# A change to a kernel

A Trainium2 kernel in raw Bass. Each change is traced through the code before it is run; then its result is given, and at the end why.

## The inputs

From the reference program:

~~~python
D_MODEL = 1024
BATCH = 1
SEQ = 512
DEPTH = 1
DEC_BATCH = 8
DEC_SEQ = 4
PAST_LEN = 1024
PAGE_SIZE = 128
HEAD_DIM = 64
N_HEADS = (D_MODEL // 2) // HEAD_DIM
H_KV = 2
GROUP = N_HEADS // H_KV
CMP_BLOCK = 32
CMP_STRIDE = 16
CMP_HIDDEN = 2 * HEAD_DIM
SEL_BLOCK = 64
TOP_N = 16
WINDOW = 512
D_CONV = D_MODEL // 2
CONV_WIDTH = 3
D_FF = 128 * ((8 * D_MODEL // 3 + 127) // 128)
N_BUCKETS = 32
MAX_DISTANCE = 128
Q_BLOCK = 64
N_SUB = 3
EPS = 1e-6
NEG_INF = -1e9
FORCE_BONUS = 1e3
IN_SIZES = (N_HEADS * HEAD_DIM, 2 * H_KV * HEAD_DIM, 2 * H_KV * HEAD_DIM, 2 * H_KV * HEAD_DIM,
            3 * N_HEADS, D_CONV, D_CONV, D_CONV, 2 * D_MODEL)
IN_WIDTH = sum(IN_SIZES)
kernel_name = "nsa_shortconv_macaron_adaln_step"
_drawn_inputs = setup_inputs
def setup_inputs(seed: int = 0) -> dict:
    key = jax.random.key(seed)
    ks = iter(jax.random.split(key, 32))
    nrm = lambda shape, scale: jax.random.normal(next(ks), shape, jnp.float32) * scale
    n_pages = PAST_LEN // PAGE_SIZE
    n_used = DEC_BATCH * n_pages
    n_phys = n_used + max(1, n_used // 4)
    win_buf = min(WINDOW, PAST_LEN)
    kv_row = (2, H_KV, HEAD_DIM)
    inputs = {
        "x_prompt": nrm((BATCH, SEQ, D_MODEL), 1.0),
        "x_sample": nrm((DEC_BATCH, DEC_SEQ, D_MODEL), 1.0),
        "cache_kv_cmp": nrm((DEPTH, n_phys, PAGE_SIZE) + kv_row, 1.0),
        "cache_kv_sel": nrm((DEPTH, n_phys, PAGE_SIZE) + kv_row, 1.0),
        "state_kv_win": nrm((DEPTH, DEC_BATCH, win_buf) + kv_row, 1.0),
        "state_conv": nrm((DEPTH, DEC_BATCH, CONV_WIDTH - 1, D_CONV), 1.0),
        "page_table": jax.random.permutation(next(ks), n_phys)[:n_used].reshape(DEC_BATCH, n_pages).astype(jnp.int32),
        "c_prompt": nrm((BATCH, D_MODEL), 1.0),
        "c_sample": nrm((DEC_BATCH, D_MODEL), 1.0),
        "w_ada": nrm((DEPTH, D_MODEL, N_SUB * 3 * D_MODEL), 0.5 * D_MODEL ** -0.5),
        "b_ada": nrm((DEPTH, N_SUB * 3 * D_MODEL), 0.02),
        "g_norm": 1.0 + nrm((DEPTH, N_SUB, D_MODEL), 0.05),
        "w_ffn1_gu": nrm((DEPTH, D_MODEL, 2 * D_FF), D_MODEL ** -0.5),
        "w_ffn1_down": nrm((DEPTH, D_FF, D_MODEL), D_FF ** -0.5),
        "w_ffn2_gu": nrm((DEPTH, D_MODEL, 2 * D_FF), D_MODEL ** -0.5),
        "w_ffn2_down": nrm((DEPTH, D_FF, D_MODEL), D_FF ** -0.5),
        "w_in": nrm((DEPTH, D_MODEL, IN_WIDTH), D_MODEL ** -0.5),
        "w_cmp1": nrm((DEPTH, 2, CMP_BLOCK, HEAD_DIM, CMP_HIDDEN), (CMP_BLOCK * HEAD_DIM) ** -0.5),
        "w_cmp2": nrm((DEPTH, 2, CMP_HIDDEN, HEAD_DIM), CMP_HIDDEN ** -0.5),
        "pe_cmp": nrm((DEPTH, 2, CMP_BLOCK, HEAD_DIM), 0.1),
        "w_conv": nrm((DEPTH, CONV_WIDTH, D_CONV), CONV_WIDTH ** -0.5),
        "w_nsa_out": nrm((DEPTH, N_HEADS * HEAD_DIM, D_MODEL), (N_HEADS * HEAD_DIM) ** -0.5),
        "w_conv_out": nrm((DEPTH, D_CONV, D_MODEL), D_CONV ** -0.5),
        "w_out": nrm((DEPTH, D_MODEL, D_MODEL), D_MODEL ** -0.5),
        "rel_bias": nrm((N_BUCKETS, N_HEADS), 0.5),
        "g_final": 1.0 + nrm((D_MODEL,), 0.05),
    }
    return inputs
def setup_inputs(seed=0):
    import zlib
    import numpy as np
    out = dict(_drawn_inputs(seed))
    spreads = {}
    factors = {'cache_kv_cmp': 7.028, 'cache_kv_sel': 8.0, 'pe_cmp': 8.0, 'rel_bias': 5.191}
    for name, (base, spread) in spreads.items():
        noise = np.random.default_rng([zlib.crc32(name.encode()), seed]).standard_normal(out[name].shape)
        drawn = base * np.exp(spread * noise) if base else spread * noise
        out[name] = __import__('jax').numpy.asarray(drawn.astype(out[name].dtype))
    for name, factor in factors.items():
        out[name] = (out[name] * factor).astype(out[name].dtype)
    return out
~~~

## The kernel

This version passes the check below. Parts that the changes do not touch are left out, as marked.

~~~python
from contextlib import ExitStack
import numpy as np
import concourse.bass as bass
from concourse import mybir
F32 = mybir.dt.float32
F32R = mybir.dt.float32r
I32 = mybir.dt.int32
ALU = mybir.AluOpType
ACT = mybir.ActivationFunctionType
AX = mybir.AxisListType
P = 128
D = 1024
KD = D // P
TP, NB, SQ = 512, 8, 4
# ... lines 15 to 20 left out
HD, NH, GQ = 64, 8, 4
PAST, PAGE = 1024, 128
NPG = PAST // PAGE
NPHYS = 80
# ... lines 25 to 42 left out
ADA_RING = 4
# ... lines 44 to 97 left out
def build(nc, d):
    with ExitStack() as ctx:
        def sb(stack, name, shape, dt=F32):
            return stack.enter_context(nc.sbuf_tensor(name, shape, dt))
        def sem(name):
            return ctx.enter_context(nc.semaphore(name))
# ... lines 104 to 136 left out
        peb = sb(ctx, "peb", [P, 2])
# ... lines 138 to 151 left out
        ptab = sb(ctx, "ptab", [1, NB * NPG], I32)
# ... lines 153 to 157 left out
        ada0 = sb(s0, "ada0", [P, ADA_RING, 4, 512])
        ch_1 = sb(s0, "ch_1", [P, 2 * NPG, 8, 2, 2, 8])
# ... lines 160 to 162 left out
        next_2 = sb(s0, "next_2", [P, 2 * NPG, 8, 2, 2, 4])
# ... lines 164 to 169 left out
        ch_0 = sb(s0, "ch_0", [P, 2 * NPG, 8, 2, 2, 8])
        sb(s0, "in_use_x", [P, KD * T])
        part0 = sb(s0, "part0", [P, 512])
# ... lines 173 to 178 left out
        next_3 = sb(s1, "next_3", [P, 2 * NPG, 8, 2, 2, 4])
        sb(s1, "in_use_c", [P, 5568])
        next_1 = sb(s1, "next_1", [P, 2 * NPG, 8, 2, 2, 4])
# ... lines 182 to 247 left out
        kv = sb(sc0, "kv", [P, 4, NPG + 4, P])
# ... lines 249 to 280 left out
        PS = ctx.enter_context(nc.psum_tensor("PS", [P, 8, 512], F32))
# ... lines 282 to 289 left out
        def ada_part(g):
            return rinv if g else part0
# ... lines 292 to 298 left out
        def cache_rows(t):
            return ch_0 if t % 2 else ch_1
# ... lines 301 to 306 left out
        PE_BANK, CMP_BANK = 6, 6
# ... lines 308 to 375 left out
        ch_in = [sem(f"ch_in{i}") for i in range(2)]
        ch_second_in = sem("ch_second_in")
        ch_third_in = sem("ch_third_in")
# ... lines 379 to 387 left out
        ada_tile_in = [sem(f"ada_tile_in{k}") for k in range(KD)]
        ada_used = sem("ada_used")
# ... lines 390 to 403 left out
        pe_part = sem("pe_part")
        pe_kept = sem("pe_kept")
        pe_ready = sem("pe_ready")
        pe_copied = sem("pe_copied")
        pre_ready = sem("pre_ready")
# ... lines 409 to 565 left out
        def _(sp_):
            e = sp_
            page_regs = [e.alloc_register(f"page{j}") for j in range(NPG)]
            e.dma_start(ptab[:, :], d["ptab"]).then_inc(ptab_in, 16)
            e.dma_start(w1_0[:, :, :], d["w1"][:, 0]).then_inc(comp_in, 16)
            def ada_rows(g, k):
                if g < ADA_LAST:
                    return d["w_ada"][4 * g:4 * g + 4, :, k, :].rearrange("l p n -> p l n")
# ... lines 574 to 577 left out
            def pages(t, starts=(0, NPG)):
                for j0 in starts:
                    e.load(page_regs, ptab[0:1, 16 * t + j0:16 * t + j0 + NPG])
                    for j in range(NPG):
                        r = e.snap(page_regs[j], min_val=0, max_val=NPHYS - 1)
                        e.dma_start(cache_rows(t)[:, j0 + j].rearrange("p a b c n -> p (a b c n)"),
                                    d["cmp_pages"][bass.ds(r, 1)].rearrange("o p n -> (o p) n")
                                    ).then_inc(ch_third_in if (t, j0) == (1, 0) else ch_in[t % 2], 16)
            def ada_load(x):
                g, k = divmod(KD + x, KD)
                if x == 0:
                    e.wait_ge(flip_ready, NH)
                if x >= ADAS:
# ... lines 591 to 605 stand in the diff
            first_raw(3)
            e.wait_ge(bias_out, 16)
            for hd in range(NH):
                e.dma_start(hank[:, hd, :], bass.AP(tensor=d["F"].tensor, offset=hd * (LA + LW) + 516,
                                                    ap=[[1, P], [1, 512]])).then_inc(hank_in, 16)
            def load(u, src, more=0):
                s = u % RAWS
                n = src.shape[-1] // P
                if u >= RAWS:
                    e.wait_ge(lo_ready, u - RAWS + 1 + more)
                e.dma_start(raw[:, s, 0:n, :].rearrange("p k m -> p (k m)"), src).then_inc(raw_in[s], 16)
            def row(ap, i):
                return ap[bass.ds(i, 1)].rearrange("o p n -> (o p) n")
            def ffn_loads(w_gu, w_dn, ug, ud):
                for u in range(4):
                    load(ug + u, w_gu[u])
                with e.Fori(0, KF // 2 - 1) as i:
                    for j in range(4):
                        load(ug + 4 + j, row(w_gu, 4 * i + 4 + j), 4 * i)
                for j, (k0, n) in enumerate(DOWN_K):
                    load(ud + j, w_dn[0][:, k0 * P:(k0 + n) * P])
                with e.Fori(1, KD) as m:
                    for j, (k0, n) in enumerate(DOWN_K):
                        load(ud + j, row(w_dn, m)[:, k0 * P:(k0 + n) * P], 4 * m)
            def ada3_load(k):
                e.dma_start(ada3(k).rearrange("p (l n) -> p l n", l=4), ada_rows(ADA_MID, k)).then_inc(ada_tile_in[k], 16)
            ADA3_AT = {8: 0, 12: 1, 16: 4, 20: 5, 24: 6}
            for u in range(4, 2 * KF):
                load(U_GU1 + u, d["w_gu1"][u])
# ... lines 635 to 639 left out
            for u in range(4 * KD):
# ... lines 641 to 644 left out
                load(U_DN1 + u, d["w_dn1"][u // 4][:, k0 * P:(k0 + n) * P])
            fd = d["F"].tensor
            L = LA + LW
            def attention_bias():
                e.wait_ge(u_lo, 2 * KD)
                e.wait_ge(mods_ready, 3)
                for b in range(4):
                    r0 = 32 * b
                    e.dma_start(bsel[r0:r0 + 32, :], bass.AP(tensor=fd, offset=0, ap=[[L, NH], [1, SQ], [1, PAST]])
                                ).then_inc(att_bias_in, 16)
                    e.dma_start(bwin[r0:r0 + 32, :], bass.AP(tensor=fd, offset=LA, ap=[[L, NH], [1, SQ], [1, WIN]])
                                ).then_inc(att_bias_in, 16)
                    e.dma_start(bnew0[r0:r0 + 32, :], bass.AP(tensor=fd, offset=PAST, ap=[[L, NH], [1, SQ], [1, SQ]])
                                ).then_inc(att_bias_in, 16)
            def cached_window(hb, v):
                for b in range(4):
                    e.dma_start(kv[:, b, NPG:NPG + 4, :], d["win_tiles"][v, 4 * hb + b]).then_inc(kv_in[0], 16)
            def cached_pages(hb, v, part, rows=range(4)):
                for b in rows:
                    j0 = (4 * hb + b) * NPG + 4 * part
                    e.load(page_regs[0:4], ptab[0:1, j0:j0 + 4])
                    for j in range(4):
                        r = e.snap(page_regs[j], min_val=0, max_val=NPHYS - 1)
                        e.dma_start(kv[:, b, 4 * part + j, :],
                                    d["sel_pages"][v][bass.ds(r, 1)].rearrange("o p n -> (o p) n")
                                    ).then_inc(kv_in[1 + part], 16)
            for n in range(23):
                load(U_WIN + n, d["w_in"][WIN_BLOCK[n]])
# ... lines 673 to 694 left out
                elif n == 12:
                    e.wait_ge(gate_out, 16)
                    for hb in range(2):
                        for b in range(4):
                            for br in range(3):
                                e.dma_start(gs[32 * b:32 * b + 32, hb, br:br + 1],
                                            bass.AP(tensor=d["gscr"].tensor, offset=br * NH * TS + SQ * (4 * hb + b),
# ... lines 702 to 712 left out
            for m in range(KD):
                load(U_CO + m, d["w_co"][m])
# ... lines 715 to 729 left out
            for x in range(2 * KD):
                load(U_MG + x, d["w_in"][23 + x])
                if x >= KD:
                    e.dma_start(d["win_old"][x - KD], d["win_src"][x - KD]).then_inc(win_sent, 16)
            def ada4_load(k):
                e.dma_start(ada4(k), ada_rows(ADA_LAST, k)).then_inc(ada_tile_in[k], 16)
            for m in range(KD):
                load(U_NSA + m, d["w_no"][m])
# ... lines 738 to 742 left out
            for m in range(KD):
                load(U_OUT + m, d["w_out"][m])
# ... lines 745 to 761 left out
        def _(e):
# ... lines 763 to 769 left out
            def add_taps(p):
                e.wait_ge(taps_copied, p)
                e.tensor_tensor(taps[:, 0:2, :], taps[:, 0:2, :], taps[:, 2:3, :].broadcast_to([P, 2, P]), ALU.add
                                ).then_inc(taps_added, 1)
            def sum_squares(n):
                e.memset(ssq[:, :], 0.0).then_inc(ssq_ready, 1)
                if n == 0:
                    e.wait_ge(x_in[0], 16)
                    for k in range(4):
                        e.wait_ge(ssq_ready, 1 + k)
# ... lines 780 to 785 stand in the diff
                        e.wait_ge(h_ready, (0, 0, KD, 2 * KD + 2)[n] + 1 + k)
                    e.wait_ge(ssq_ready, 8 * n + (n == 3) + 1 + k)
                    e.tensor_tensor(sq[:, :], h[:, bass.ds(k, 1), :].rearrange("p o t -> p (o t)"),
                                    h[:, bass.ds(k, 1), :].rearrange("p o t -> p (o t)"), ALU.mult).then_inc(sq_ready, 1)
                    e.wait_ge(sq_ready, 7 * n + (n == 3) + 1 + k)
                    e.tensor_tensor(ssq[:, :], ssq[:, :], sq[:, :], ALU.add).then_inc(ssq_ready, 1)
                if n == 2:
                    e.wait_ge(sq_ready, 20)
# ... lines 794 to 808 left out
            for n in range(4):
# ... lines 810 to 815 left out
                        e.tensor_tensor(mB(m), mB(m), sgB[:, m % 2, :], ALU.add).then_inc(mb_ready, 1)
                    e.wait_ge(mb_ready, KD)
                    e.wait_ge(p_pv, TR0[-1])
                    e.memset(csil4[:, :, :], 0.0).then_inc(csil4_zero, 1)
                    for m in range(KD - 2):
                        e.wait_ge(psum_free, O_NSA + m + 1)
                        e.tensor_tensor(work(m), work(m), mB(m), ALU.add).then_inc(m_ready, 1)
                if n > 0:
# ... lines 824 to 830 stand in the diff
                        add_taps(p)
                if n == 3:
                    e.wait_ge(ssq_ready, 8 * n + 9)
                    e.wait_ge(sq_last, 5)
                    e.tensor_tensor(ssq[:, 0:HT], ssq[:, 0:HT], rinv[:, 0:HT], ALU.add).then_inc(end_added, 1)
                if n < 3:
                    e.wait_ge(mods_ready, n + 1)
                    modulate_samples(n)
                if n == 0:
                    for p in range(6, 8):
                        add_taps(p)
                if n == 1:
                    e.wait_ge(psum_free, O_WIN + 22)
                    e.tensor_copy(conv_st[:, 0:CONV_S].rearrange("p (c b q) -> p c b q", c=KC, b=NB),
                                  fulls[:, :, :, 2:2 + SQ]).then_inc(conv_packed, 1)
                    e.tensor_copy(conv_st[:, CONV_S:CONV_END].rearrange("p (c j) -> p c j", c=KC),
                                  fullp[:, :, TP:TP + 2]).then_inc(conv_packed, 1)
        @block.scalar
        def _(e):
            e.dma_start(cs[:, :, :], d["cT"]).then_inc(cond_in, 16)
# ... lines 851 to 873 stand in the diff
                    e.wait_ge(pe_copied, 1)
                elif t:
                    e.wait_ge(cmp_ready, t)
                e.wait_ge(pre_ready, p + 1)
                if p == 0:
                    pre = PS[:, 4, 1:257].rearrange("p (g b n) -> p g b n", g=2, b=2)
                    for g in range(2):
                        ins = e.activation(hid[:, c, g, :, 0:NC], pre[:, g, :, 0:NC],
                                           ACT.Gelu_apprx_tanh, bias=peb[:, c:c + 1])
                    ins.then_inc(hid_ready, 1)
                    return
# ... lines 885 to 890 stand in the diff
                    ins = e.activation(hid[:, c, :, :, odd:odd + 2 * n - 1:2].rearrange("p g b n -> p (g b) n"),
                                       taps[:, odd, :].rearrange("p (x n) -> p x n", x=4)[:, :, 0:n],
                                       ACT.Gelu_apprx_tanh, bias=peb[:, c:c + 1])
                ins.then_inc(hid_ready, 1)
            def split(u, more=0, nk=None):
                n = nk or unit_k(u)
                e.wait_ge(raw_in[u % RAWS], 16 * (u // RAWS + 1) + 4 * more)
                if u >= SPLITS:
                    e.wait_ge(unit_used, u - SPLITS + 1 + more)
                e.activation(wh[:, u % SPLITS, 0:n, :], raw[:, u % RAWS, 0:n, :], ACT.Copy).then_inc(hi_ready, 1)
            def split_first(u):
# ... lines 902 to 904 left out
                e.activation(wh[:, u % SPLITS, 0:n, :], raw[:, u % RAWS, 0:n, :], ACT.Copy).then_inc(hi_half, 1)
            def split_second(u):
                n = unit_k(u) // 2
                e.wait_ge(unit_used, u - SPLITS + 1)
                e.activation(wh[:, u % SPLITS, n:2 * n, :], raw[:, u % RAWS, n:2 * n, :], ACT.Copy).then_inc(hi_ready, 1)
# ... lines 910 to 915 left out
            def norm(n, hi=None):
# ... lines 917 to 920 left out
                def rounded(k):
                    e.wait_ge(nt_mod, 8 * n + k + 1)
                    e.wait_ge(ns_mod, 8 * n + k + 1)
                    if n == 1:
                        e.activation(hi[:, k, :], work(k), ACT.Copy).then_inc(u_hi, 1)
                    else:
                        e.activation(x_rounded(k, 0), halves(normed(n, k)), ACT.Copy).then_inc(u_hi, 1)
# ... lines 928 to 938 left out
            def split_ahead(u):
                e.wait_ge(raw_in[u % RAWS], 16 * (u // RAWS + 1))
                e.wait_ge(unit_used, U_OUT)
                e.activation(wh_ahead[:, u - U_GU2, :, :], raw[:, u % RAWS, :, :], ACT.Copy).then_inc(hi_ready, 1)
            def norm_halves():
# ... lines 944 to 958 left out
                def rounded(a, k):
# ... lines 960 to 962 left out
                    e.activation(X[:, x_set(k, a), 0, k % 4, :], normed(2, k)[:, side(a)], ACT.Copy).then_inc(u_hi, 1)
# ... lines 964 to 986 left out
                e.activation(wh[:, u % SPLITS, :, :], raw[:, u % RAWS, :, :], ACT.Copy).then_inc(hi_ready, 1)
            def hi(ug, n, i, j):
# ... lines 989 to 999 left out
                ins = e.activation(half_slot(wh, ug, q), operand(ug, i, j), ACT.Copy)
# ... lines 1001 to 1004 left out
            def copied(n, i, j, dst):
                wait_used(e, (U_GU1, U_GU2)[n], n, i, j)
                e.activation(dst, triple(i, 0), ACT.Copy).then_inc(st_copied, 1)
            def token_hi(n, name):
                e.wait_ge(t_made, 4 * n + MADE.index(name) + 1)
                e.activation(X[:, SETS[name], 0], Xf[:, SETS[name], 1], ACT.Copy).then_inc(t_hi, 1)
            def hidden_hi(fi, og):
                e.wait_ge(psum_free, og + 2 * fi + 2)
                e.activation(hidden(fi), hx[:, fi, :], ACT.Copy).then_inc(hid_hi, 1)
# ... lines 1014 to 1019 left out
            def gate_units(ug, ud, og, n):
# ... lines 1021 to 1042 left out
                for i in range(1, STEPS):
# ... lines 1044 to 1050 left out
                    for fi in ROUND_AT.get(f, []):
                        if n == 0 and fi == 6:
                            e.wait_ge(ada_used, ADA_GROUPS * KD)
# ... lines 1054 to 1066 left out
                e.activation(wh[:, ud % SPLITS, 0:unit_k(ud), :], raw[:, ud % RAWS, 0:unit_k(ud), :], ACT.Copy
# ... lines 1068 to 1075 left out
            def down(ud):
# ... lines 1077 to 1082 left out
                for j, (k0, n) in enumerate(DOWN_K):
                    e.wait_ge(raw_in[(last + j) % RAWS], 16 * ((last + j) // RAWS + 1))
                    e.activation(wh_end[:, k0:k0 + n, :], raw[:, (last + j) % RAWS, 0:n, :], ACT.Copy
# ... lines 1086 to 1095 left out
                    e.wait_ge(ms_ready, a + 5)
                    factors = root5[:, 0:3] if a else rinv[:, part]
                    e.activation(factors, factors, ACT.Sqrt).then_inc(root_ready, 1)
            def down1():
                for u in range(4 * KD):
                    split(U_DN1 + u + 2)
            e.wait_ge(ch_second_in, 16 * NPG)
            e.wait_ge(ch_third_in, 16 * NPG)
# ... lines 1104 to 1123 stand in the diff
            split(1)
            norm(0)
            cache_hidden(6)
            cache_hidden(7)
            split_first(U_GU1 + 2)
            gate_units(U_GU1, U_DN1, O_GU1, 0)
            down1()
            norm(1, uh2)
            def s_turned(hb, k):
                if (k, hb) == (6, 1):
                    e.wait_ge(v_used, 1)
                for q in (2 * (k - 6), 2 * (k - 6) + 1):
                    e.wait_ge(s_work, S_ITEMS * hb + 5 + q + 1)
                    bank = PS[:, turned_bank(q), :].rearrange("p (a r) -> p a r", a=4)
                    if q < 3:
                        e.activation(pT[:, 4 * q:4 * q + 4, :], bank, ACT.Copy).then_inc(s_free, 1)
                    else:
                        e.activation(pT[0:TS, 12:14, :], bank[0:TS, 0:2, :], ACT.Copy)
                        e.activation(pT[0:NC, 14, :], bank[0:NC, 2, :], ACT.Copy).then_inc(s_free, 1)
# ... lines 1143 to 1147 left out
            def s_summed(hb):
                e.wait_ge(v_used, hb + 1)
                e.activation(sx[:, :], PS[:, S_BANK, 0:P], ACT.Copy).then_inc(s_sum, 1)
            def s_output(hb):
                e.wait_ge(s_out, hb + 1)
                for g in range(2):
                    for q in range(SQ):
                        ins = e.activation(sample_o(oh, g, hb, q), sample_psum(g, hb, q), ACT.Copy)
# ... lines 1156 to 1165 left out
            for n in range(23):
# ... lines 1167 to 1170 left out
                if n == N_GATE:
# ... lines 1172 to 1174 left out
                    for q in range(SQ):
                        ins = e.activation(grev[:, :, SQ - 1 - q],
                                           gT[:, TP:T].rearrange("p (b q) -> p b q", b=NB)[:, :, q], ACT.Copy)
                    ins.then_inc(grev_ready, 1)
                if n == 12:
                    e.wait_ge(prep_ready, 1)
                    for c in range(2):
                        e.activation(hidp[:, c, :, 0:NCP],
                                     PS[:, PREP_BANK, P * c + 1:P * c + 65].rearrange("p (g n) -> p g n", g=2)[:, :, 0:NCP],
                                     ACT.Gelu_apprx_tanh, bias=peb[:, c:c + 1]).then_inc(hidp_ready, 1)
                if n >= 13 and (n - 13) % 3 == 0:
                    e.wait_ge(psum_free, O_WIN + n + 1)
                    e.activation(yh[:, (n - 13) // 3, :], tmp[:, 1, :], ACT.Copy).then_inc(y_hi, 1)
                for step in SAMPLE_AT.get(n, []):
                    s_step(*step)
            def last_pages(b):
                if b == 0:
                    e.wait_ge(s_work, S_ITEMS + 4)
                j0 = (4 + b) * NPG + 4
                e.load(page_regs_a[0:4], ptab[0:1, j0:j0 + 4])
                for j in range(4):
                    r = e.snap(page_regs_a[j], min_val=0, max_val=NPHYS - 1)
                    e.dma_start(kv[:, b, 4 + j, :], d["sel_pages"][1][bass.ds(r, 1)].rearrange("o p n -> (o p) n")
# ... lines 1198 to 1231 left out
            def p_output(j):
                i = JOBS[j][0]
                e.wait_ge(p_pv, TR0[j + 1])
                e.activation(oh[:, :, P * i:P * i + P], prompt_psum(), ACT.Copy).then_inc(po_hi, 1)
            def p_turned(j, t):
# ... lines 1237 to 1242 left out
                e.activation(pTp[0:n, tr % 2, :], PS[0:n, TURN_BANK[tr % 2], :], ACT.Copy).then_inc(p_trc, 1)
# ... lines 1244 to 1272 left out
            for m in range(KD + 1):
                if m < KD:
                    split(U_NSA + m + 2)
                if m:
                    e.wait_ge(m_ready, m)
                    e.activation(mh[:, m - 1, :], work(m - 1), ACT.Copy).then_inc(m_hi, 1)
# ... lines 1279 to 1292 left out
        def _(e):
# ... lines 1294 to 1302 left out
            def keep_part(g):
                n = ada_columns(g)
                e.wait_ge(ada_used, KD * (g + 1))
                if g:
                    e.wait_ge(ada_turned, g)
                e.tensor_copy(ada_part(g)[:, 0:n], PS[:, ada_bank(g), 0:n]).then_inc(part_copied, 1)
# ... lines 1309 to 1323 left out
            def half_gate(n):
                at_n = mods[:, 24 * n + 16:24 * n + 24, :]
                return e.tensor_scalar(at_n, at_n, 0.5, None, ALU.mult)
            def turn_bias(hd):
                e.wait_ge(flip_ready, hd + 1)
                e.tensor_copy(toep[:, hd, :], PS[:, FLIP_BANK[hd % 2], :]).then_inc(flip_copied, 1)
            def cache_keys(t):
                e.wait_ge(cmp_ready, t + 1)
# ... lines 1332 to 1354 stand in the diff
                y = next_rows(t)[:, :, :, c].rearrange("p j l g n -> p (j l) g n")
                last = 15 * 8
                e.tensor_tensor(y[:, :, :, 0:3], x[:, :, :, 1:4, 0], x[:, :, :, 0:3, 1], ALU.subtract)
                e.tensor_tensor(y[:, 0:last, :, 3], x[:, 8:16 * 8, :, 0, 0], x[:, 0:last, :, 3, 1], ALU.subtract)
                e.tensor_tensor(y[:, last:16 * 8, :, 3], x[:, last:16 * 8, :, 3, 0],
                                x[:, last:16 * 8, :, 3, 1], ALU.subtract).then_inc(next_made, 1)
                e.wait_ge(next_made, p)
                e.tensor_tensor(x[:, :, :, :, 0], x[:, :, :, :, 0], x[:, :, :, :, 1], ALU.subtract).then_inc(folded, 1)
            def lo(u, more=0, nk=None):
                n = nk or unit_k(u)
                e.wait_ge(hi_ready, u + 1 + more)
                e.tensor_tensor(wl[:, u % SPLITS, 0:n, :], raw[:, u % RAWS, 0:n, :], f(wh[:, u % SPLITS, 0:n, :]),
                                ALU.subtract).then_inc(lo_ready, 1)
# ... lines 1368 to 1392 left out
            def norm(n, hi=None, low=None):
                def scaled(k):
                    if k == 0:
                        e.tensor_tensor(normed(n, k)[:, 0:HT], h[:, k, 0:HT], rinv_psum(n)[:, 0, :], ALU.mult)
                        e.wait_ge(spread_ready, 2 * n + 2)
                        e.tensor_tensor(normed(n, k)[:, HT:T], h[:, k, HT:T], rinv_psum(n)[:, 1, :], ALU.mult
                                        ).then_inc(nt_ready, 1)
                    else:
                        e.tensor_tensor(halves(normed(n, k)), halves(h[:, k, :]), rinv_psum(n), ALU.mult
# ... lines 1402 to 1425 stand in the diff
                            e.wait_ge(u_lo, 8 * n + k)
                        scaled(k + 3)
                    e.wait_ge(u_hi, 8 * n + k + 1)
                    if n == 1:
                        e.tensor_tensor(low[:, k, :], work(k), f(hi[:, k, :]), ALU.subtract).then_inc(u_lo, 1)
                    else:
                        e.tensor_tensor(x_rounded(k, 1), halves(normed(n, k)), f(x_rounded(k, 0)), ALU.subtract
                                        ).then_inc(u_lo, 1)
                if n == 0:
                    cache_keys(2)
                lo_first((U_GU1, U_WIN, U_GU2)[n] + 2)
                e.wait_ge(u_lo, 8 * n + KD)
            def residual(m, more, gate, slot, of, n):
                at = slice(m, m + 1) if isinstance(more, int) else bass.ds(more + m, 1)
                gat = slice(gate + m, gate + m + 1) if isinstance(more, int) else bass.ds(more + m + gate, 1)
# ... lines 1441 to 1453 left out
            def norm_halves():
# ... lines 1455 to 1514 left out
                lo(U_GU2 + 2)
            def at(base, i, step):
                return slice(base, base + 1) if isinstance(i, int) else bass.ds(step * i + base, 1)
# ... lines 1518 to 1559 left out
            def first_layer(u):
# ... lines 1561 to 1564 left out
                if x == 0 and 1 <= g < ADA_GROUPS:
                    keep_part(g)
# ... lines 1567 to 1569 left out
            def gate_units(ug, ud, og, n, nn):
# ... lines 1571 to 1605 left out
                lo(ug + 3)
# ... lines 1607 to 1611 left out
                if n == 0:
                    cache_keys(3)
# ... lines 1614 to 1677 left out
                lo(ud)
# ... lines 1679 to 1682 left out
                lo(ud + 1)
# ... lines 1684 to 1688 left out
            def down1():
                for u in range(4 * KD):
                    if u < 4 * KD - 1:
                        lo(U_DN1 + u + 2)
# ... lines 1693 to 1695 left out
                lo(U_DN1 + 4 * KD + 1)
            def down(ud, od, gate, n_):
                with e.Fori(0, KD // 2 - 1) as i:
                    for m in range(2):
                        for j in range(4):
                            lo(ud + 4 * m + j + 2, 8 * i)
# ... lines 1702 to 1704 left out
                lo(last - 2)
                lo(last - 1)
# ... lines 1707 to 1712 left out
            def end_norm(od, gate):
# ... lines 1714 to 1750 left out
                e.tensor_scalar(r3, PS[:, 5, 0:3], 1.0 / D, EPS, ALU.mult, ALU.add).then_inc(ms_ready, 1)
                e.wait_ge(root_ready, 6)
                e.reciprocal(r3, r3).then_inc(rinv_ready, 1)
                e.wait_ge(rinv_ready, 6)
                e.tensor_tensor(rinv[:, HT:HT + 2 * P].rearrange("p (t q) -> p t q", t=2),
                                ident.unsqueeze(1).broadcast_to([P, 2, P]),
                                r3[:, 0:2].unsqueeze(2).broadcast_to([P, 2, P]), ALU.mult)
                e.tensor_scalar(rinv[:, HT + 2 * P:T], ident[:, 3 * P - HT:P], r3[:, 2:3], None, ALU.mult
                                ).then_inc(diag_ready, 1)
# ... lines 1760 to 1766 stand in the diff
            e.tensor_tensor(rinv[:, :], normed(0, 4), normed(0, 5), ALU.add).then_inc(x_sum, 1)
            for k in (6, 7):
                e.wait_ge(x_sq, k - 3)
                e.wait_ge(x_sum, k - 5)
                e.tensor_tensor(rinv[:, :], rinv[:, :], normed(0, k), ALU.add).then_inc(x_sum if k == 6 else sq_last, 1)
            e.wait_ge(vec_in, 16)
            e.wait_ge(consts_in, 16)
            norm(0)
            gate_units(U_GU1, U_DN1, O_GU1, 0, 0)
            down1()
            norm(1, uh2, ul2)
            keep_part(ADA_MID)
# ... lines 1779 to 1883 left out
            for n in range(23):
# ... lines 1885 to 1938 left out
                if n:
                    lo(U_WIN + n + 2)
# ... lines 1941 to 1951 left out
            for m in range(KD):
# ... lines 1953 to 1957 left out
                if m:
                    lo(U_CO + m + 2)
# ... lines 1960 to 1999 left out
            lo(U_MG + 2)
            s_output(1)
            for j in range(len(JOBS)):
# ... lines 2003 to 2005 left out
                if j == 0:
                    lo(U_MG + 3)
                elif closes(j - 1):
                    p_output(j - 1)
                for part_ in range(len(fills(j - 1)) if j else 0):
                    if (j - 1, part_) in GATE_DONE:
                        lo(U_MG + GATE_DONE[j - 1, part_] + 2)
            p_output(len(JOBS) - 1)
            lo(U_NSA + 1)
# ... lines 2015 to 2017 left out
            for m in range(KD):
                lo(U_NSA + m + 2)
# ... lines 2020 to 2032 left out
            for m in range(KD - 2):
                lo(U_OUT + m + 2)
# ... lines 2035 to 2037 left out
            keep_part(ADA_LAST)
# ... lines 2039 to 2043 left out
        def _(e):
# ... lines 2045 to 2051 left out
            def position_bias():
                e.wait_ge(comp1_in, 16)
                e.wait_ge(pad_zero, 1)
                e.wait_ge(vec_in, 16)
                for c in range(2):
                    for kt in range(16):
                        q = kt % 4
                        ins = mm(PS[32 * q:32 * q + 32, PE_BANK, P * c:P * c + P],
                                 vec[:, V_PE + 16 * c + kt:V_PE + 16 * c + kt + 32], (w1_0, w1_1)[c][:, kt, :],
                                 start=kt < 4, stop=kt >= 12, skip_group_check=True)
                ins.then_inc(pe_part, 1)
            def position_total():
                e.wait_ge(pe_kept, 1)
                for c in range(2):
                    ins = mm(PS[:, PE_BANK, 2 * P + c:2 * P + c + 1], part0[:, P * c:P * c + P], cst[:, C_SUM:C_SUM + 1],
                             start=True, stop=True)
                ins.then_inc(pe_ready, 1)
            def compress(p, products=range(24)):
                t, c = divmod(p, 2)
                if products[0] == 0:
                    e.wait_ge(w1_summed, c + 1)
                    e.wait_ge(folded, p)
                    if p >= 2:
                        e.wait_ge(hid_ready, p - 1)
                w1 = (w1_0, w1_1)[c]
                for x in products:
                    kind, lp = divmod(x, 8)
                    rows = cache_rows(t)[:, :, lp, c, :, :]
                    w, moving, slot = ((w1_sum[:, c, lp, :], rows[:, :, :, 1:8:2], 2),
                                       (w1[:, lp, :], rows[:, :, :, 0:8:2], 0),
                                       (w1[:, 8 + lp, :], next_rows(t)[:, :, lp, c, :, :], 1))[kind]
                    ins = mm(PS[:, 4 + p % 2, P * slot:P * slot + P].rearrange("p (g j n) -> p g j n", g=2, n=4),
                             w, moving.rearrange("p j g n -> p g j n"),
                             start=(x == 0), stop=(x == 23), skip_group_check=True)
                if products[-1] == 23:
                    ins.then_inc(pre_ready, 1)
            def compress_first():
                e.wait_ge(comp_in, 16)
                for b in range(2):
                    js = slice(NPG * b, NPG * b + NPG)
                    if b == 0:
                        e.wait_ge(ch_in[0], 16 * NPG)
                    else:
                        e.wait_ge(ch_second_in, 16 * NPG)
                    for x in range(16):
                        m, lp = divmod(x, 8)
                        ins = mm(PS[:, 4, 1 - m:257 - m].rearrange("p (g j n) -> p g j n", g=2, n=8)[:, :, js],
                                 w1_0[:, 8 * m + lp, :],
                                 cache_rows(0)[:, js, lp, 0, :, :].rearrange("p j g n -> p g j n"),
                                 start=(x == 0), stop=(x == 15), skip_group_check=True)
                ins.then_inc(pre_ready, 1)
            def compressed(t):
                e.wait_ge(w2_in, 16)
                e.wait_ge(hid_ready, 2 * t + 2)
                if t:
                    e.wait_ge(cmp_copied, t)
                else:
                    e.wait_ge(pe_copied, 1)
                for g in range(2):
                    mm(PS[64 * g:64 * g + 64, CMP_BANK, 0:2 * NC].rearrange("p (b n) -> p b n", b=2), w2[:, 0, :],
                       hid[:, 0, g, :, 0:NC], start=True, stop=True)
                for b in range(2):
                    for g in range(2):
                        c0 = P + b * P + 64 * g
                        ins = mm(PS[0:NC, CMP_BANK, c0:c0 + HD], hid[:, 1, g, b, 0:NC], w2[:, 1, :], start=True, stop=True)
                ins.then_inc(cmp_ready, 1)
            def ada_step(x):
                g, k = divmod(x, KD)
                n = ada_columns(g)
                if g == 0:
                    e.wait_ge(ada_tile_in[k], 16)
                elif g == ADA_MID:
                    e.wait_ge(ada_tile_in[k], 2 * 16)
                elif g == ADA_LAST:
                    e.wait_ge(ada_tile_in[k], 3 * 16)
                else:
                    e.wait_ge(ada_in[x % ADAS], 16 * ((x - KD) // ADAS + 1))
                if k == 0 and g == 1:
                    e.wait_ge(flip_copied, NH)
                elif k == 0 and g == 2:
                    e.wait_ge(flip_copied, NH)
                    e.wait_ge(ada_copied, 1)
                cond = csil4 if g == ADA_LAST else csil
                for q in range(4):
                    w = ada0[:, k % ADA_RING, q, :] if g == 0 else ada3(k)[:, n * q:n * q + n] if g == ADA_MID else ada4(k)[:, 2 * q:2 * q + 2, :] if g == ADA_LAST else \
                        ada[:, x % ADAS, n * q:n * q + n]
                    ins = mm(PS[32 * q:32 * q + 32, ada_bank(g), 0:n], cond[:, k, :], w,
                             start=(k == 0), stop=(k == KD - 1), skip_group_check=True)
                ins.then_inc(ada_used, 1)
# ... lines 2141 to 2213 left out
            def norm_sum(n):
# ... lines 2215 to 2218 left out
                if n == 1:
                    for k in STEPS_AT[0]:
                        ada_step(ADA_MID * KD + k)
# ... lines 2222 to 2226 left out
            def norm_spread(n):
                if n == 0:
                    e.wait_ge(f_copied, 4)
                elif n == 1:
                    for k in STEPS_AT[1]:
                        ada_step(ADA_MID * KD + k)
# ... lines 2233 to 2236 left out
            def norm_halves():
# ... lines 2238 to 2276 left out
                ada_step(ADA_LAST * KD + next(steps))
                for a in range(2):
                    for k in range(KD):
# ... lines 2280 to 2288 left out
                        for _ in range({1: 1, 2: 1, 3: 1, 4: 1, 5: 1, 6: 1, 7: 1}.get(k, 0) if a == 0 else 0):
                            ada_step(ADA_LAST * KD + next(steps))
# ... lines 2291 to 2303 left out
            def first_layer(u):
# ... lines 2305 to 2309 left out
                if 0 <= u - ADA_UNIT < (ADA_GROUPS - 1) * KD:
                    ada_step(KD + u - ADA_UNIT)
# ... lines 2312 to 2314 left out
            def gate_units(ug, og, n, nn):
# ... lines 2316 to 2324 left out
                if n == 0:
                    compressed(3)
# ... lines 2327 to 2410 left out
            position_bias()
            compress(1, range(0, 6))
            e.wait_ge(csil_ready, 1)
            e.wait_ge(consts_in, 16)
            position_total()
            compress(1, range(6, 24))
            compress(2)
            compressed(0)
            ada_step(0)
# ... lines 2420 to 2437 stand in the diff
            compressed(2)
            compress(7)
            gate_units(U_GU1, O_GU1, 0, 0)
            down1()
            norm_sum(1)
            norm_spread(1)
            for k in STEPS_AT[2]:
                ada_step(ADA_MID * KD + k)
            def s_step(hb, k):
# ... lines 2447 to 2462 left out
                elif k <= 3:
                    x0 = {1: NPG, 2: 0, 3: 4}[k]
# ... lines 2465 to 2696 left out
def _layout(x_prompt, x_sample, cache_kv_cmp, cache_kv_sel, state_kv_win, state_conv, page_table, c_prompt, c_sample,
            w_ada, b_ada, g_norm, w_ffn1_gu, w_ffn1_down, w_ffn2_gu, w_ffn2_down, w_in, w_cmp1, w_cmp2, pe_cmp,
# ... lines 2699 to 2714 left out
    cmp_pages = cache_kv_cmp[0].reshape(NPHYS, 8, 8, 2, 2, 2, HD)
    cmp_pages = cmp_pages.transpose(0, 3, 6, 2, 4, 5, 1).reshape(NPHYS, P, 256)
    sel = cache_kv_sel[0].reshape(NPHYS, PAGE, 2, P)
# ... lines 2718 to 2721 left out
    a = {
        "ptab": page_table.reshape(1, -1),
        "w1": w1, "w2": w_cmp2[0].transpose(1, 0, 2), "vec": vec, "cst": cst, "oneh": oneh,
        "relx": np.concatenate([rel_bias, np.full((1, NH), NEG, np.float32)]),
        "cmp_pages": cmp_pages,
# ... lines 2727 to 2732 left out
        "w_ada": _tiles(w_ada[0][:, :ADA_LATE * P], 512).reshape(NADA, P, KD, 512),
        "w_ada_t": _tiles(w_ada[0][:, ADA_LATE * P:]),
# ... lines 2735 to 2769 left out
~~~

## The check

Each version is built for the chip and then run in the instruction-level simulator with its race detector on. The run must end, and the outputs must be finite and agree with the reference within bounds. A version can fail by a data race, a semaphore race, a deadlock, NaN or inf, wrong values, a read of memory that it has not written, or a refusal by the build. The simulator fills memory that was never written with NaN and refuses most reads of bytes that still belong to an earlier tile.

## Change 1, to the kernel above

~~~diff
--- before.py
+++ after.py
@@ -591,15 +591,20 @@
                     e.wait_ge(ada_used, KD + x - ADAS + 1)
                 e.dma_start(ada[:, x % ADAS, :].rearrange("p (l n) -> p l n", l=4), ada_rows(g, k)
                             ).then_inc(ada_in[x % ADAS], 16)
+            for k in range(ADA_RING, KD):
+                e.wait_ge(ada_used, k - ADA_RING + 1)
+                e.dma_start(ada0[:, k % ADA_RING, :, :], d["w_ada"][0:4, :, k, :].rearrange("l p n -> p l n")
+                            ).then_inc(ada_tile_in[k], 16)
             pages(0, (0,))
+            e.wait_ge(pre_ready, 6)
             e.dma_start(w1_1[:, :, :], d["w1"][:, 1]).then_inc(comp1_in, 16)
             pages(1)
             e.wait_ge(f_copied, 4)
             e.dma_start(d["F"], Fsb[:, :]).then_inc(bias_out, 16)
             e.wait_ge(pre_ready, 2)
-            pages(2)
+            pages(2, (0,))
             e.wait_ge(pre_ready, 4)
-            pages(3)
+            pages(3, (0,))
             first_raw(0)
             first_raw(1)
             first_raw(2)
@@ -780,6 +785,8 @@
                         e.tensor_tensor(sq[:, :], h[:, k, :], h[:, k, :], ALU.mult).then_inc(sq_ready, 1 if k < 3 else 4)
                         e.wait_ge(sq_ready, 1 + k)
                         e.tensor_tensor(ssq[:, :], ssq[:, :], sq[:, :], ALU.add).then_inc(ssq_ready, 1 if k < 3 else 4)
+                        if k == 1:
+                            add_taps(1)
                     return
                 with e.Fori(0, KD - 3 if n == 2 else KD - 1) as k:
                     if n:
@@ -824,7 +831,6 @@
                     e.wait_ge(ssum_ready, n + (n == 3))
                 else:
                     weight_sums()
-                    add_taps(1)
                 sum_squares(n)
                 if n == 0:
                     for p in range(2, 6):
@@ -851,23 +857,29 @@
             e.dma_start(oneh[:, :], d["oneh"]).then_inc(bias_in, 16)
             e.dma_start(relx[:, :], d["relx"]).then_inc(bias_in, 16)
             def ada0_load(k):
-                if k >= ADA_RING:
-                    e.wait_ge(ada_used, k - ADA_RING + 1)
-                e.dma_start(ada0[:, k % ADA_RING, :, :], d["w_ada"][0:4, :, k, :].rearrange("l p n -> p l n")
+                e.dma_start(ada0[:, k, :, :], d["w_ada"][0:4, :, k, :].rearrange("l p n -> p l n")
                             ).then_inc(ada_tile_in[k], 16)
             page_regs_a = [e.alloc_register(f"page_a{j}") for j in range(NPG)]
+            def second_pages(t):
+                j0 = 16 * t + NPG
+                e.load(page_regs_a, ptab[0:1, j0:j0 + NPG])
+                for j in range(NPG):
+                    r = e.snap(page_regs_a[j], min_val=0, max_val=NPHYS - 1)
+                    e.dma_start(cache_rows(t)[:, NPG + j].rearrange("p a b c n -> p (a b c n)"),
+                                d["cmp_pages"][bass.ds(r, 1)].rearrange("o p n -> (o p) n")).then_inc(ch_second_in, 16)
             e.wait_ge(ptab_in, 16)
-            e.load(page_regs_a, ptab[0:1, NPG:2 * NPG])
-            for j in range(NPG):
-                r = e.snap(page_regs_a[j], min_val=0, max_val=NPHYS - 1)
-                e.dma_start(cache_rows(0)[:, NPG + j].rearrange("p a b c n -> p (a b c n)"),
-                            d["cmp_pages"][bass.ds(r, 1)].rearrange("o p n -> (o p) n")).then_inc(ch_second_in, 16)
+            second_pages(0)
             e.dma_start(vec[:, 0:V_END], d["vec"]).then_inc(vec_in, 16)
             e.dma_start(cst[:, :], d["cst"]).then_inc(consts_in, 16)
             e.dma_start(w2[:, :, :], d["w2"]).then_inc(w2_in, 16)
             e.wait_ge(cond_in, 16)
             e.wait_ge(csil_zero, 1)
             e.activation(csil[:, :, 0:NMOD], cs[:, :, :], ACT.Silu).then_inc(csil_ready, 1)
+            def position_bias():
+                e.wait_ge(pe_part, 1)
+                e.activation(part0[:, 0:2 * P], PS[:, PE_BANK, 0:2 * P], ACT.Copy).then_inc(pe_kept, 1)
+                e.wait_ge(pe_ready, 1)
+                e.activation(peb[:, :], PS[:, PE_BANK, 2 * P:2 * P + 2], ACT.Copy).then_inc(pe_copied, 1)
             def cache_hidden(p):
                 t, c = divmod(p, 2)
                 if p == 0:
@@ -885,6 +897,11 @@
                 e.wait_ge(hid_ready, p)
                 e.activation(taps[:, :, :].rearrange("p s n -> p (s n)"), PS[:, 4 + p % 2, 0:3 * P], ACT.Copy
                              ).then_inc(taps_copied, 1)
+                if p in (1, 3):
+                    second_pages((p + 3) // 2)
+                if p == 1:
+                    ada0_load(2)
+                    ada0_load(3)
                 e.wait_ge(taps_added, p)
                 for odd in range(2):
                     n = 32 - odd
@@ -1104,20 +1121,17 @@
             for half in range(2):
                 ks = slice(4 * half, 4 * half + 4)
                 e.dma_start(h[:, ks, :], d["xT"][:, ks, :]).then_inc(x_in[half], 16)
-            for k in range(4):
+            for k in range(2):
                 ada0_load(k)
+            position_bias()
             cache_hidden(0)
             cache_hidden(1)
             e.wait_ge(x_in[1], 16)
             for k in range(4, KD):
                 e.activation(normed(0, k), h[:, k, :], ACT.Square).then_inc(x_sq, 1)
-            ada0_load(4)
             cache_hidden(2)
             cache_hidden(3)
-            ada0_load(5)
             root(0)
-            ada0_load(6)
-            ada0_load(7)
             cache_hidden(4)
             cache_hidden(5)
             split(0)
@@ -1332,23 +1346,20 @@
                 e.tensor_copy(kcT[:, 2 * t:2 * t + 2, :], PS[:, CMP_BANK, 0:2 * NC].rearrange("p (b n) -> p b n", b=2))
                 e.tensor_copy(vc[:, 2 * t:2 * t + 2, :], PS[0:NC, CMP_BANK, P:3 * P].rearrange("p (b f) -> p b f", b=2)
                               ).then_inc(cmp_copied, 1)
-            def position_bias():
-                e.wait_ge(pe_part, 1)
-                e.tensor_copy(part0[:, 0:2 * P], PS[:, PE_BANK, 0:2 * P]).then_inc(pe_kept, 1)
-                e.wait_ge(pe_ready, 1)
-                e.tensor_copy(peb[:, :], PS[:, PE_BANK, 2 * P:2 * P + 2]).then_inc(pe_copied, 1)
             def fold(p):
                 t, c = divmod(p, 2)
                 if t == 0:
                     e.wait_ge(ch_in[0], 16 * NPG)
                     e.wait_ge(ch_second_in, 16 * NPG)
                 elif t == 2:
-                    e.wait_ge(ch_in[0], 16 * 3 * NPG)
+                    e.wait_ge(ch_in[0], 16 * 2 * NPG)
+                    e.wait_ge(ch_second_in, 16 * 2 * NPG)
                 elif t == 1:
                     e.wait_ge(ch_third_in, 16 * NPG)
                     e.wait_ge(ch_in[1], 16 * NPG)
                 else:
-                    e.wait_ge(ch_in[1], 16 * 3 * NPG)
+                    e.wait_ge(ch_in[1], 16 * 2 * NPG)
+                    e.wait_ge(ch_second_in, 16 * 3 * NPG)
                 if t == 3:
                     e.wait_ge(bias_out, 16)
                 x = cache_rows(t)[:, :, :, c].rearrange("p j l g (n a) -> p (j l) g n a", a=2)
@@ -1402,24 +1413,24 @@
                                         ).then_inc(nt_ready, 1)
                 if n == 0:
                     fold(4)
+                    cache_keys(0)
+                    fold(5)
                 inv_root(n)
                 if n == 0:
-                    fold(5)
                     e.wait_ge(pre_ready, 4)
                     e.wait_ge(spread_ready, 1)
                 for k in range(KD if n == 0 else 3):
                     scaled(k)
                 if n == 0:
-                    cache_keys(0)
                     fold(6)
                     fold(7)
                     cache_keys(1)
+                    keep_part(0)
                     lo(0)
-                    lo(1)
-                    keep_part(0)
                     add_bias(0)
                     e.wait_ge(ada_copied, 1)
                     gain(0).then_inc(mods_ready, 1)
+                    lo(1)
                 for k in range(KD):
                     if n and k + 3 < KD:
                         if n == 1 and k:
@@ -1760,7 +1771,6 @@
                 e.wait_ge(spread_ready, 7)
                 outputs(1, END_TILES)
             fold(1)
-            position_bias()
             fold(2)
             fold(3)
             e.wait_ge(x_sq, 2)
@@ -2420,18 +2430,16 @@
             compress(3)
             ada_step(1)
             norm_sum(0)
-            compress(4, range(0, 12))
+            compress(4)
+            ada_step(2)
+            compressed(1)
             norm_spread(0)
-            compress(4, range(12, 24))
-            ada_step(2)
+            compress(5, range(0, 12))
             ada_step(3)
-            compressed(1)
-            ada_step(4)
-            compress(5)
-            ada_step(5)
+            compress(5, range(12, 24))
             compress(6, range(0, 12))
-            ada_step(6)
-            ada_step(7)
+            for k in range(4, KD):
+                ada_step(k)
             compress(6, range(12, 18))
             ada_turn(0)
             compress(6, range(18, 24))
~~~

### Trace

1. Hunks in diff order.
- Sync queue: four `ada0` reloads (k = 4..7, slots 0..3, `ada_tile_in[k]`) move ahead of `pages(0, (0,))`, each behind `ada_used`. A `pre_ready` wait of 6 appears before the `w1_1` load. `pages(2)` and `pages(3)` shrink to first halves.
- `sum_squares(0)`: `add_taps(1)` moves inside, after k = 1, and is removed from after `weight_sums()`.
- Scalar queue: `ada0_load` loses its wait and modulus; `second_pages` is added; `position_bias` arrives with `part0`, `peb`, `pe_kept`, `pe_copied`.
- `cache_hidden(1)` and `(3)` issue `second_pages(2)` and `(3)`; `(1)` also issues `ada0_load(2)` and `(3)`.
- Scalar main sequence: only `ada0_load` 0 and 1 come early; loads 4 to 7 are removed.
- Vector queue: `position_bias` is removed, the `fold` waits get new counts, and `norm(0)` is reordered.
- Tensor queue: compress, compressed and ada_step calls are reordered after `norm_sum(0)`.

2. Sync hunk, first loop. `for k in range(ADA_RING, KD)` is at the same indentation as `def ada_load`, so it is block code that runs before the pages. ADA_RING = 4 and KD = 8. The first trip, k = 4, executes `e.wait_ge(ada_used, 1)` and then loads slot 0. The middle trip k = 5 waits for 2 and loads slot 1; the last, k = 7, waits for 4 and loads slot 3. As slot protection this is correct: slot 0 was read by `ada_step(0)`, whose increment makes `ada_used` 1. The question is whether `ada_used` can reach 1 while the sync queue stands here.

3. `ada_used` is incremented by `ins.then_inc(ada_used, 1)` in `ada_step`. The first printed call in the tensor program is `ada_step(0)`, after `position_bias()`, `compress(1, range(0, 6))`, `position_total()`, `compress(1, range(6, 24))`, `compress(2)` and `compressed(0)`. The tensor queue must pass all of these first.

4. What `position_bias()` on the tensor queue needs: its first line is `e.wait_ge(comp1_in, 16)`. The printed increment of `comp1_in` is on the sync queue: `e.dma_start(w1_1[:, :, :], d["w1"][:, 1]).then_inc(comp1_in, 16)`. That line comes after the new loop and after `pages(0, (0,))`. The sync engine executes its waits in its own instruction stream, so the DMA is not issued while the sequencer waits for `ada_used`.
The edges are: sync at `ada_used >= 1` needs `ada_step(0)`; `ada_step(0)` is behind tensor's `comp1_in >= 16`; `comp1_in` needs a DMA behind the sync wait. With all values at 0, neither side moves.

5. Could the lines left out in the tensor program before `position_bias()` hold an early `ada_step`? `ada_step(0)` is called at a printed place with x = 0 and g = 0, and `ada_step(1)`, `(2)`, `(3)` and 4..7 also appear in print. The count that `keep_part(0)` expects, `KD * 1` = 8, is exactly these eight calls. An extra hidden increment would break that count, so none is available.

6. A second path reaches the same stop. `compress_first` waits `ch_in[0], 16 * NPG` = 128. Those eight increments come from `pages(0, (0,))`, also behind the new wait. `fold(0)` and `fold(1)` on the vector queue wait for that same 128, and `compress(1)` and `compress(2)` wait for `folded` 1 and 2. The first half of table 0's pages is never fetched.

7. The next new wait, `e.wait_ge(pre_ready, 6)` before `w1_1`. Suppose the loop were passable. `pre_ready` counts one for `compress_first` and one per finished `compress(p)`, so 6 is reached at `compress(5)`. `compress(1)` multiplies by `w1_1`, and `position_bias` before it on the tensor queue waits for `comp1_in`. The DMA that gives `comp1_in` now stands behind `pre_ready` 6, while `pre_ready` can be at most 1 before it. This is an independent cycle, equally certain.
`pages(1)` also stands behind it, and `fold(2)` needs `ch_third_in` and `ch_in[1]`, which `compress(2)` depends on.

8. Page counts in `fold`. `ch_in[0]` receives 8 increments of 16 from `pages(0, (0,))` and 8 from `pages(2, (0,))`: 256 = 16 * 2 * 8. For `ch_in[1]`, table 1 uses `ch_third_in` for its first half and `ch_in[1]` for its second (128), then `pages(3, (0,))` adds 128: 256. `ch_second_in` runs 128, 256, 384 for tables 0, 2, 3. The `fold` constants match. The Trainium skill's page on DMA warns that two DMAs in flight sharing one semaphore can mislead an intermediate threshold; tables 2 and 3 are separated by `cache_hidden(1)` and `(3)`, whose later `second_pages(3)` follows `hid_ready` and `pre_ready` progress. The counts themselves agree.

9. Scalar `second_pages(2)` writes the upper half of `ch_1` after `pre_ready` 2, reached through `cache_hidden(1)`; table 0's products have read it by then. `second_pages(3)` follows `pre_ready` 4 and writes `ch_0`, whose table 1 products have ended. These overwrites are ordered.

10. Scalar `position_bias` waits `pe_part`, copies PSUM bank 6 columns 0..255 to `part0`, then waits `pe_ready` and writes `peb`. ScalarE may read PSUM and write SBUF. `cache_hidden(0)` follows on the same queue with a `pe_copied` wait, which covers the `peb` read. Later, `keep_part(0)` writes `part0` after `ada_used` 8, which is after `position_total` in tensor order. No fault is visible here.

11. Moving `add_taps(1)` into `sum_squares` puts it after `ssq_ready` 2, and it waits `taps_copied` 1. Scalar's copy needs `compress(1)` but nothing from later vector squares. The move closes no loop, though `compress(1)` itself never runs because of step 4.

12. Weighing. The slot reuse of `ada0`, the page counts and the scalar PSUM reads hold. Both added sync waits precede the very DMAs that the tensor queue needs before it can satisfy them. The `ada_used >= 1` wait is met first, is certain on every schedule, and needs no unseen line. The forecast is that sync stops at it, tensor and vector stop waiting for pages and `w1_1`, and the run never ends.

Verdict before the run: it deadlocks (chance of passing: 2 in 100).

### Result

The version deadlocked.

~~~text
DeadlockException: Deadlock detected!
simulate(): machine quiescent with 42 timeline(s) still parked — deadlock:
  core 0 I-1829: parked on SemWait { wait: SyncWait { sync_type: semaphore, id: 107, ant_name: Some("comp1_in"), wait_mode: sem_ge_imm, wait_value: Some(16), wait_reg: None }, receive_overhead_ns: 35 }
  core 0 I-2177: parked on SemWait { wait: SyncWait { sync_type: semaphore, id: 113, ant_name: Some("ch_third_in"), wait_mode: sem_ge_imm, wait_value: Some(128), wait_reg: None }, receive_overhead_ns: 4 }
  core 0 I-4912: parked on SemWait { wait: SyncWait { sync_type: semaphore, id: 110, ant_name: Some("ch_in0"), wait_mode: sem_ge_imm, wait_value: Some(128), wait_reg: None }, receive_overhead_ns: 11 }
  core 0 I-56: parked on SemWait { wait: SyncWait { sync_type: semaphore, id: 133, ant_name: Some("ada_used"), wait_mode: sem_ge_imm, wait_value: Some(1), wait_reg: None }, receive_overhead_ns: 0 }
  core 0 I-8195: parked on SemWait { wait: SyncWait { sync_type: semaphore, id: 110, ant_name: Some("ch_in0"), wait_mode: sem_ge_imm, wait_value: Some(128), wait_reg: None }, receive_overhead_ns: 29 }
[cut]
~~~

## Trying a fix

Steps 2 to 4 and 7 already found this: I-56 is parked on `ada_used` 1 and I-1829 on `comp1_in` 16; the page waits `ch_in0` and `ch_third_in` (128 each) follow. The visible message is cut. Both new sync waits must stand behind `w1_1` and all page loads.

~~~diff
--- before.py
+++ after.py
@@ -592,10 +592,5 @@
                 e.dma_start(ada[:, x % ADAS, :].rearrange("p (l n) -> p l n", l=4), ada_rows(g, k)
                             ).then_inc(ada_in[x % ADAS], 16)
-            for k in range(ADA_RING, KD):
-                e.wait_ge(ada_used, k - ADA_RING + 1)
-                e.dma_start(ada0[:, k % ADA_RING, :, :], d["w_ada"][0:4, :, k, :].rearrange("l p n -> p l n")
-                            ).then_inc(ada_tile_in[k], 16)
             pages(0, (0,))
-            e.wait_ge(pre_ready, 6)
             e.dma_start(w1_1[:, :, :], d["w1"][:, 1]).then_inc(comp1_in, 16)
             pages(1)
@@ -606,4 +601,9 @@
             e.wait_ge(pre_ready, 4)
             pages(3, (0,))
+            for k in range(ADA_RING, KD):
+                e.wait_ge(ada_used, k - ADA_RING + 1)
+                e.dma_start(ada0[:, k % ADA_RING, :, :], d["w_ada"][0:4, :, k, :].rearrange("l p n -> p l n")
+                            ).then_inc(ada_tile_in[k], 16)
+            e.wait_ge(pre_ready, 6)
             first_raw(0)
             first_raw(1)
@@ -899,4 +899,5 @@
                              ).then_inc(taps_copied, 1)
                 if p in (1, 3):
+                    e.wait_ge(ch_second_in, 16 * NPG * ((p + 1) // 2))
                     second_pages((p + 3) // 2)
                 if p == 1:
~~~

Steps 0 to 3 and `compress(5)` need only `w1_1` and tables 0 to 2, so both moved waits can be met, and steps 4 to 7 get their loads. The hidden risk is `ch_second_in`: table 3's increments could stand in for table 2's missing ones at 256, so scalar now waits before it issues them. Left-out waits, PSUM banks and aliases under the reordered tensor calls remain the main doubt, a modest one. Chance of passing: 77 in 100.

The patched version passed the check.

The run confirms that the deadlock is gone, not run on a chip. It does not prove the `ch_second_in` wait, which was never tested alone and is redundant at `p == 1`. "must stand behind `w1_1` and all page loads" is false for `pages(3, (0,))`: steps 0 to 3 and `compress(5)` do not read table 3. "need only" omits `w1_0` and `f_copied`. `first_raw(0)` now waits for `pre_ready` 6, which no printed line requires.

## Why change 1 failed

The deciding rule comes from the code: a wait must not stand before a DMA, in the same queue, on which the awaited increment depends. In the original kernel the waited `ada0` reloads sat on the scalar queue, so none of sync's DMAs stood behind their waits, and `w1_1` had no `pre_ready` wait before it. The cycle is in the program's own semaphores, so a chip would hang too; not run.

The trace in hindsight. The forecast was right; steps 2 to 4 decided it, and step 6 likely names where tensor actually stopped.

Step 6 is false: "`fold(0)` and `fold(1)` on the vector queue wait". The printed calls start at `fold(1)`; table 0's first half-product goes through `compress_first`.

Step 8 is false: "tables 2 and 3 are separated by". `second_pages(3)` follows `pre_ready` 4, which needs no arrival of `second_pages(2)`, so both can be in flight on `ch_second_in` while `fold(4)` waits for 256. Table 3's increments are then ordered neither after that wait nor after the increments it counts. By the code that is a further fault, masked here and not run; in the patched version scalar waits for 256 before it issues `second_pages(3)`.

Step 11 is false in "later vector squares": `sum_squares` stands in the program between sync's and scalar's, not in the vector program that holds `fold`. That the move closes no loop does not depend on this.

Step 7's second cycle is sound by the code, and the patched version has it removed. The trace missed a further cycle: scalar's `ch_third_in` wait stands before `ada0_load(0)`, whose tile `ada_step(0)` needs, and `pages(1)` stands behind sync's wait.

To carry over. When a wait is added to a queue, alone or with a reload moved from another engine's queue, list every DMA that now stands behind the wait and check whether the awaited increment needs one of them. Where two batches share a semaphore, check that the second batch's increments are ordered after the wait that counts only the first, or after the first batch's increments, for example by a wait for the first batch before the second is issued.
